# A change to a kernel

A Trainium2 kernel in Tile. Each change is traced through the code before it is run; then its result is given, and at the end why.

## The inputs

From the reference program:

~~~python
D_MODEL = 1024
BATCH = 1
SEQ = 512
DEPTH = 2
GRID_W = 64
CTX_LEN = 256
A_GROUPS = 4
A_GROUP_DIM = 128
A_WIDTH = A_GROUPS * A_GROUP_DIM
B_WIDTH = 512
CONV_WIDTH = 31
CONV_PAD = (CONV_WIDTH - 1) // 2
AB_IN = A_WIDTH + 2 * B_WIDTH
AB_MIX = A_WIDTH + B_WIDTH
C_HEADS = 4
C_KV_HEADS = 2
C_GROUP = C_HEADS // C_KV_HEADS
C_HEAD_DIM = 128
C_WIDTH = C_HEADS * C_HEAD_DIM
C_KV_WIDTH = C_KV_HEADS * C_HEAD_DIM
D_HEADS = 4
D_NOPE = 128
D_ROPE = 64
D_V = 128
Q_LORA = 384
KV_LORA = 256
D_WIDTH = D_HEADS * D_V
CD_IN = C_WIDTH + 2 * C_KV_WIDTH + Q_LORA + KV_LORA + D_ROPE
CD_SPLITS = [C_WIDTH, C_WIDTH + C_KV_WIDTH, C_WIDTH + 2 * C_KV_WIDTH,
             C_WIDTH + 2 * C_KV_WIDTH + Q_LORA, C_WIDTH + 2 * C_KV_WIDTH + Q_LORA + KV_LORA]
CD_MIX = C_WIDTH + D_WIDTH
Q_BLOCK = 128
ROPE_THETA = 10000.0
N_GROUPS = 4
EXPERTS_PER_GROUP = 8
N_EXPERTS = N_GROUPS * EXPERTS_PER_GROUP
TOP_K = 2
EXPERT_FF = 512
EXPERT_BLOCK = 128
N_MOD = 6
RMS_EPS = 1e-6
DEPTH_2 = 1
def setup_inputs(seed=0):
    out = dict(first_inputs(seed))
    for name, value in second_inputs(seed + 1).items():
        if name != "x":
            out[name + "_2"] = value
    return out
def setup_inputs(seed=0):
    import zlib
    import numpy as np
    out = dict(_drawn_inputs(seed))
    spreads = {}
    factors = {'ctx': 4.233,
     'norm_mix_g': 3.633,
     'conv_b': 6.257,
     'conv_norm_g': 4.451,
     'q_norm_g': 8.0,
     'k_norm_g': 8.0,
     'cq_norm_g': 8.0,
     'ckv_norm_g': 8.0,
     'w_uq': 2.687,
     'router_grp_b': 5.963,
     'router_exp_b': 7.002,
     'norm_ffn1_2': 2.935,
     'norm_mix_2': 4.056,
     'cmp_pe_k_2': 8.0,
     'cmp_pe_v_2': 3.309,
     's5_a_re_2': 64.0,
     's5_a_im_2': 17.019,
     's5_log_dt_2': 20.285,
     's5_b_re_2': 29.726,
     's5_b_im_2': 32.011,
     's5_c_re_2': 31.025,
     's5_c_im_2': 31.909,
     's5_b_glu_2': 64.0,
     'norm_ffn2_2': 3.22,
     'norm_ple_2': 52.584}
    for name, (base, spread) in spreads.items():
        noise = np.random.default_rng([zlib.crc32(name.encode()), seed]).standard_normal(out[name].shape)
        drawn = base * np.exp(spread * noise) if base else spread * noise
        out[name] = jnp.asarray(drawn.astype(out[name].dtype))
    for name, factor in factors.items():
        out[name] = (out[name] * factor).astype(out[name].dtype)
    return out
~~~

## The kernel

This version passes the check below. Parts that the changes do not touch are left out, as marked.

~~~python
from contextlib import ExitStack
from itertools import chain
import numpy as np
import concourse.bass as bass
import concourse.tile as tile
import concourse.bacc as bacc
from concourse import mybir
from concourse.bass_utils import run_bass_kernel_spmd
DT = mybir.dt
F32 = DT.float32
F32R = DT.float32r
BF = DT.bfloat16
# ... lines 13 to 17 left out
L, CL, T, D = 512, 256, 768, 1024
KD = 8
CH = 1024
EPS = 1e-6
AX = mybir.AxisListType
NE = 32
NX = 15
FIRST = (2, 2)
MANY = (8, 4)
Q_LORA, KV_LORA = 384, 256
BIG = 1 << 20
SEGS = [(0, 512), (512, 256)]
class Split:
    def __init__(self, hi, lo):
        self.hi, self.lo = hi, lo
    def __getitem__(self, ix):
        return Split(self.hi[ix], self.lo[ix])
class Tiles:
    def __init__(self, n, first):
        self.n, self.parts = n, [first]
# ... lines 38 to 42 left out
class Kernel:
    def __init__(self, tc, A):
        self.tc, self.nc, self.A = tc, tc.nc, A
        self.n = 0
        self.live = []
        self.fenced, self.behind, self.last_raw, self.in_turn = 0, [], None, False
        self.pe_turn, self.pe_last = False, None
    def uid(self, s):
        self.n += 1
        return f"{s}_{self.n}"
    def spread(self, g):
        if g is not None and next(g, self) is not self:
            self.live.append(g)
    def tick(self):
        self.live = [g for g in self.live if next(g, self) is not self]
# ... lines 58 to 71 left out
    def split_tile(self, pool, shape, tag, bufs=None):
        kw = {} if bufs is None else {"bufs": bufs}
        return Split(pool.tile(shape, F32R, name=self.uid(tag + "h"), tag=tag + "h", **kw),
                     pool.tile(shape, F32R, name=self.uid(tag + "l"), tag=tag + "l", **kw))
    def turn_of(self, rings):
        at = rings[0][2][0] % sum(r[1] for r in rings)
        rings[0][2][0] += 1
        for pool, n, _, *tag in rings:
            if at < n:
                return (pool, *tag)
            at -= n
    def raw(self, src, queue=None):
        pool, *tag = self.turn_of(self.rings)
        t = pool.tile([128, CH], F32, name=self.uid("raw"), tag=(tag or ["raw"])[0])
# ... lines 86 to 91 left out
        with ExitStack() as st:
            ins = self.behind.pop(0) if self.behind else None
# ... lines 94 to 110 left out
    def fence(self):
        self.fenced = 3
    def blocks(self, src):
        total = src.shape[1]
        for o in range(0, total, CH):
            n = min(CH, total - o)
            w = self.weight(src[:, o:o + n])
            for b in range(0, n, 128):
                yield w[:, b:b + 128]
# ... lines 120 to 125 left out
        mm(ps, a.hi, b.hi, start=start, stop=False)
        mm(ps, a.hi, b.lo, start=False, stop=False)
        mm(ps, a.lo, b.hi, start=False, stop=stop)
# ... lines 129 to 132 left out
        return self.psum.tile([128, 512], F32, name=self.uid("ps"), tag=tag, bufs=self.banks[tag])
    def linear(self, blocks, X, kt, nt, segs, evac, lead=0, prek=None, each=None):
        nt = list(nt)
        while nt:
            ns, nt = (nt[:lead], nt[lead:]) if lead else (nt[:1], nt[1:])
            pss = [[self.bank() for _ in segs] for _ in ns]
# ... lines 139 to 146 left out
            lead = 0
# ... lines 148 to 163 left out
        ps = self.bank(tag)
# ... lines 165 to 179 left out
    def rows(self, r, q, tag="mm"):
# ... lines 181 to 186 left out
    def normed(self, dst, k, x, r, segs, gains, shifts, pool):
        nc = self.nc
        t = pool.tile([128, x.shape[-1]], F32, name=self.uid("nt"), tag="tmp", bufs=2)
        for i, (o, c) in enumerate(segs):
            s = slice(o, o + c)
            nc.vector.scalar_tensor_tensor(t[:, s], x[:, s], gains[i], r[:, s], op0=ALU.mult, op1=ALU.mult)
            hi, lo = dst.hi[:, k, s], dst.lo[:, k, s]
            if shifts is None:
                nc.scalar.activation(hi, t[:, s], AF.Copy)
                nc.vector.tensor_tensor(lo, t[:, s], hi.bitcast(F32), ALU.subtract)
            else:
                nc.scalar.activation(hi, t[:, s], AF.Identity, bias=shifts[i])
                nc.vector.scalar_tensor_tensor(lo, t[:, s], shifts[i], hi.bitcast(F32),
                                               op0=ALU.add, op1=ALU.subtract)
    def gained(self, dst, k, x, gain):
        self.nc.scalar.activation(dst.hi[:, k], x, AF.Copy, scale=gain)
        self.nc.vector.scalar_tensor_tensor(dst.lo[:, k], x, gain, dst.hi[:, k].bitcast(F32), op0=ALU.mult, op1=ALU.subtract)
    def setup(self, ctx):
        tc, nc, A = self.tc, self.nc, self.A
# ... lines 206 to 209 left out
        self.wrings = [(pool("wsp", 3), 3, [0])]
# ... lines 211 to 220 left out
        self.gcol = cst.tile([128, 10, 8], F32, name="gcol")
        nc.gpsimd.dma_start(self.gcol, A["gcol"])
# ... lines 223 to 230 left out
        for l, n in enumerate(FIRST):
# ... lines 232 to 237 left out
    def right(self, name):
        st = ExitStack()
        return st, st.enter_context(self.tc.tile_pool(name=self.uid(name), bufs=1, side="right", reuse_waits="tile"))
    def open_x(self, ctx, n):
        st, self.xp = self.right("xp")
# ... lines 243 to 249 stand in the diff
    def load_x(self):
        self.X = self.xp.tile([128, KD, T], F32, name="X", tag="X")
        for k in range(KD):
            self.nc.sync.dma_start(self.X[:, k], self.A["xT"][:, k])
    def mod_start(self, pool):
        nc, A = self.nc, self.A
# ... lines 256 to 268 left out
    def mod_parts(self, l, a, b, step=1):
# ... lines 270 to 272 left out
        ps = self.bank("mod")
        for i, n in enumerate(ns):
# ... lines 275 to 281 left out
            yield
        t = self.mp.tile([128, 512], F32, name=self.uid("modt"), tag="fold")
        nc.scalar.activation(t, ps, AF.Copy)
        p2 = self.bank()
        for b in range(4):
            nc.tensor.matmul(p2[:, 2 * m * b:2 * m * b + 2 * m], t[:, 128 * b:128 * b + 128], self.sel[:, :2 * m],
                             start=True, stop=True)
        v = lambda u: u[:, l].rearrange("p (n b) j -> p b n j", b=4)[:, :, a:a + step * (m - 1) + 1:step]
        nc.vector.tensor_tensor(v(self.mod), p2[:, :8 * m].rearrange("p (b n j) -> p b n j", b=4, j=2),
# ... lines 291 to 295 left out
    def gain(self, pool, l, part, g, ks=slice(0, 8)):
        n = ks.stop - ks.start
        t = pool.tile([128, n, 2], F32, name=self.uid("gain"))
        self.nc.vector.scalar_tensor_tensor(t, self.mod[:, l, part * 8 + ks.start:part * 8 + ks.stop], 1.0,
                                            self.gcol[:, g, ks].unsqueeze(2).to_broadcast([128, n, 2]),
# ... lines 301 to 303 left out
        nc, V = self.nc, self.nc.vector
# ... lines 305 to 334 left out
    def mixer0(self):
        tc, nc, A = self.tc, self.nc, self.A
        V = nc.vector
        with ExitStack() as st:
# ... lines 339 to 373 left out
            def evac(n, o, c, ps):
# ... lines 375 to 384 left out
                else:
# ... lines 386 to 388 left out
                    P = pa[0][:, n - 8, o:o + c]
# ... lines 390 to 398 left out
            W = self.blocks(A["w_in_ab"])
# ... lines 400 to 440 left out
            W = self.blocks(A["w_out_ab"])
            W = chain([next(W) for _ in range(16)], W)
# ... lines 443 to 469 left out
        V = self.nc.vector
        tt = v.shape[1]
        m = pool.tile([128, tt], F32, name=name + "m")
        V.tensor_reduce(m, v, axis=AX.X, op=ALU.max)
# ... lines 474 to 478 left out
        V.tensor_reduce(i, t, axis=AX.X, op=ALU.min)
# ... lines 480 to 483 left out
        nc, V = self.nc, self.nc.vector
# ... lines 485 to 489 left out
        ps = self.bank()
# ... lines 491 to 496 left out
    def router(self, l, lt, pool, p2, n_tok):
        nc = self.nc
        V = nc.vector
        tt = n_tok // 128
# ... lines 501 to 512 left out
        m1, i1, o1 = self.first_max(pool, es, 8, "a")
        V.scalar_tensor_tensor(es, o1, -1e30, es, op0=ALU.mult, op1=ALU.add)
        m2, i2, o2 = self.first_max(pool, es, 8, "b")
        ex = mk("ex", tt)
# ... lines 517 to 529 left out
        ps = self.bank()
# ... lines 531 to 536 left out
        V.tensor_reduce(rg, eg, axis=AX.X, op=ALU.add)
        V.reciprocal(rg, rg)
        den = mk("den", tt)
        V.tensor_scalar(den, ex, 1.0, None, op0=ALU.add)
# ... lines 541 to 551 left out
        V.tensor_reduce(pos, ox, axis=AX.X, op=ALU.add)
# ... lines 553 to 555 left out
    def places(self, l, pool, tt):
        V = self.nc.vector
        oh, pos, _, cnt = self.choice
# ... lines 559 to 565 left out
        V.tensor_reduce(rank, gt, axis=AX.X, op=ALU.add)
        oxr, rk = mk("ox", tt, 2, NE), mk("rk", tt, 2)
        V.tensor_tensor(oxr, oh, rank.unsqueeze(1).unsqueeze(1).to_broadcast([128, tt, 2, NE]), ALU.mult)
        V.tensor_reduce(rk, oxr, axis=AX.X, op=ALU.add)
        g, gi, odd, slot = mk("g", tt, 2), mk("gi", 2, tt, 2, dt=I32), mk("odd", 2, tt, 2), mk("slot", tt, 2)
        V.tensor_scalar(g, rk, float(n1), 0.0, op0=ALU.subtract, op1=ALU.max)
# ... lines 572 to 583 left out
        V.scalar_tensor_tensor(g, g, 128.0, pos, op0=ALU.add, op1=ALU.is_le)
        V.scalar_tensor_tensor(slot, odd[:, 0], 64.0, pos, op0=ALU.mult, op1=ALU.add)
        V.scalar_tensor_tensor(slot, g, float(BIG), slot, op0=ALU.mult, op1=ALU.add)
# ... lines 587 to 589 left out
        V = self.nc.vector
# ... lines 591 to 595 left out
        V.tensor_reduce(f, gt, axis=AX.X, op=ALU.add)
# ... lines 597 to 602 left out
        V.scalar_tensor_tensor(self.cap, self.cap, 128.0, light, op0=ALU.add, op1=ALU.add)
# ... lines 604 to 612 left out
        V = nc.vector
        tt = n_tok // 128
        n, m = rhs.shape[-1] // 3, rhs.shape[-1]
        ps = self.bank()
# ... lines 617 to 633 left out
        nc, V = self.nc, self.nc.vector
# ... lines 635 to 645 left out
        V.tensor_tensor_scan(pos, one, ok, 0.0, op0=ALU.mult, op1=ALU.add)
# ... lines 647 to 655 left out
        at = f("xat", 1)
        V.memset(at, 0.0)
        self.more = (lst, xl, at)
    def overflow(self, l, n_tok, h2d, Yd, p2, x):
        tc, nc = self.tc, self.nc
        V = nc.vector
        tt = n_tok // 128
        lst, xl, at = self.more
        oh, pos, v3, _ = self.choice
        nb = nc.values_load(xl[:, 0:1], min_val=0, max_val=NX)
# ... lines 666 to 706 left out
    eys = 2
    ahead = (24, 24)
    def moe(self, l, n_tok, fg, side_work):
        tc, nc, A = self.tc, self.nc, self.A
        V = nc.vector
        X = self.X
        tt = n_tok // 128
        segs = [s for s in SEGS if s[0] < n_tok]
        h2d = self.dram.tile([n_tok, D], F32, name=f"h2d{l}")
        Yd = self.dram.tile([2 * n_tok, D], F32, name=f"yd{l}")
        with ExitStack() as st:
            self.psums(st, mm=3, dn=2, tp=3)
            pool = st.enter_context(tc.tile_pool(name=f"moe{l}", bufs=1, reuse_waits="tile"))
            xg0 = pool.tile([128, D], F32, name="xg0")
            nc.gpsimd.memset(xg0, 0.0)
            with ExitStack() as st1:
                self.rings.append((st1.enter_context(tc.tile_pool(name=f"raw{l}", bufs=self.more_raw[l], reuse_waits="tile")), self.more_raw[l], None))
                wsp, n = self.wrings[0][:2]
                self.rings += [(wsp, n, None, "wh"), (wsp, n, None, "wl")]
                with ExitStack() as st2:
                    p2 = st2.enter_context(tc.tile_pool(name=f"moeh{l}", bufs=1, reuse_waits="tile"))
# ... lines 728 to 776 left out
                    def token_major():
                        for t in range(tt):
                            i = 0 if t < 4 else 1
                            for b in range(2):
                                hr = p2.tile([128, 512], F32, name=self.uid("hr"), tag="hr", bufs=self.hrs)
# ... lines 782 to 786 left out
                                if self.xshift is not None:
                                    nc.scalar.activation(hr, ps, AF.Copy, scale=q[:, t:t + 1])
                                elif 2 * t + b < self.quick:
                                    V.scalar_tensor_tensor(hr, ps, q[:, t:t + 1], sh, op0=ALU.mult, op1=ALU.add)
                                else:
                                    nc.scalar.activation(hr, ps, AF.Copy, scale=q[:, t:t + 1])
                                    nc.gpsimd.tensor_tensor(hr, hr, sh, ALU.add)
                                put_back.append(nc.sync.dma_start(h2d[128 * t:128 * t + 128, 512 * b:512 * b + 512], hr).ins)
                    self.router(l, lt, pool, p2, n_tok)
                    oh, pos, v3, _ = self.choice
                    n1 = FIRST[l] + MANY[l]
                    nb = 1 + MANY[l] + (NE - n1) // 2
                    def lists(name, one_hot, place, bufs):
                        n = one_hot.shape[-1]
                        rhs = p2.tile([128, tt, 2, 3 * n + n % 2], F32R, name=name + "rhs")
# ... lines 802 to 806 left out
                        return self.slots(pool, p2, place, rhs, n_tok, name, bufs)
                    one, place, none = [p2.tile([128, tt, 2], F32, name=x) for x in ("fone", "fplace", "fnone")]
# ... lines 809 to 814 left out
                    self.behind = [None] * self.ahead[l] + put_back[1::2]
                    with tc.issue_after(self.tok_last):
                        placed = self.places(l, p2, tt)
                    later = lists("s", *placed, 4)
                    self.order_list(l, pool, p2)
                    srow, stok, swt = [lambda b, x=x, y=y: y[:, b - 1:b] if b else x for x, y in zip(first, later)]
                turn = [0]
                for i in range(nb - 1 - MANY[l]):
                    turn += [1 + i] * (i < MANY[l]) + [1 + MANY[l] + i]
                pair = n1 - 2 * (1 + MANY[l])
                ranks = lambda b: [0, 1] if b == 0 else [b + 1] if b <= MANY[l] else [2 * b + pair, 2 * b + pair + 1]
# ... lines 826 to 832 stand in the diff
                        x = xg[e % 3]
                        nc.gpsimd.indirect_dma_start(
                            out=x, out_offset=None, in_=h2d,
                            in_offset=bass.IndirectOffsetOnAxis(ap=stok(turn[e]), axis=0),
                            bounds_check=n_tok - 1, oob_is_err=False)
                        ex.append(self.expert(p2, l, [self.ranked_expert(l, r) for r in ranks(turn[e])], x))
                        next(ex[e])
                    def put(e, y):
                        ysc.append(nc.gpsimd.indirect_dma_start(
                            out=Yd, out_offset=bass.IndirectOffsetOnAxis(ap=srow(turn[e]), axis=0),
                            in_=y, in_offset=None, bounds_check=2 * n_tok - 1, oob_is_err=False))
                        for s in ysc[:-1]:
                            tc.declare_no_dep(ysc[-1].ins, s.ins, reason="distinct rows")
                    toks = self.acc[:, :n_tok]
# ... lines 847 to 853 stand in the diff
                            V.scalar_tensor_tensor(YS.lo[:, o], pss[b], w, YS.hi[:, o].bitcast(F32), op0=ALU.mult, op1=ALU.subtract)
                        tokf = p2.tile([128, 1], F32, name=self.uid("tokf"), tag="tokf", bufs=2)
# ... lines 856 to 867 stand in the diff
                    def add_rows():
                        Yv = Yd.rearrange("(t p j) d -> t p j d", p=128, j=2)
                        ys = []
                        for t in range(tt):
                            ys.append(p2.tile([128, 2, D], F32, name=self.uid("yr"), tag="yr", bufs=2))
                            nc.gpsimd.dma_start(ys[t], Yv[t])
                        yield
                        for t, y in enumerate(ys):
                            V.tensor_tensor(y[:, 0], y[:, 0], y[:, 1], ALU.add)
                            for b in range(2):
# ... lines 878 to 881 left out
                                for k in range(4):
                                    xs = X[:, 4 * b + k, 128 * t:128 * t + 128]
                                    V.scalar_tensor_tensor(xs, ps[:, 128 * k:128 * k + 128], self.mcol(l, 5, 4 * b + k, 0 if t < 4 else 1),
# ... lines 885 to 891 stand in the diff
                    nc.gpsimd.memset(xg[2], 0.0)
                    for e in range(nb):
                        if e == 0:
                            with tc.issue_after(last.ins), tc.issue_after(after_q):
                                next(ex[e])
                        else:
                            if e == own[1]:
                                self.hook, self.pe_turn = (1, rows), True
                            next(ex[e])
                        if e + 1 < nb:
                            start(e + 1)
# ... lines 903 to 910 stand in the diff
                                if e == own[0]:
                                    next(rows)
                        next(ex[e])
                        if e == 2:
                            with tc.issue_after(self.split_last):
                                self.extra(pool)
                            z = p2.tile([128, 2, D], F32, name="zero", tag="yr", bufs=2)[:, 0]
                            nc.gpsimd.memset(z, 0.0)
                            for i in own:
                                put(i, z)
                        if e == self.pause:
                            self.overflow(l, n_tok, h2d, Yd, p2, xg[(e + 2) % 3])
                            self.pe_last = None
# ... lines 924 to 936 stand in the diff
                        self.pe_turn = False
                        return adds
                    sums = [self.bank() for _ in segs]
                    x2 = []
                    for k in adds:
                        if k % 2 == 0:
                            x2 += list(p2.tile([128, 2, D], F32, name=self.uid("x2"), tag="yr", bufs=2).rearrange("p a b -> a p b"))
# ... lines 944 to 956 stand in the diff
        if self.hook:
            for _ in range(self.hook[0]):
                next(self.hook[1], None)
    def pe(self, f, *a, **kw):
        with ExitStack() as st:
            if self.pe_turn and self.pe_last:
                st.enter_context(self.tc.issue_after(self.pe_last))
            i = f(*a, **kw).ins
        self.pe_last = i
        return i
    def group_sums(self, banks, lhs, xs, segs, j):
        for ps, (o, c) in zip(banks, segs):
            for g, x in enumerate(xs):
                self.pe(self.nc.tensor.matmul, ps[32 * g:32 * g + 32, :c], lhs(4 * j + g), x[:, o:o + c], start=j == 0, stop=j == 1,
                        tile_position=(0, 32 * g))
    def group_cols(self, pool, banks, segs, m, ps, tag, bufs):
        nc = self.nc
        sel = pool.tile([128, m], F32, name="qsel")
        for i in range(m):
# ... lines 976 to 985 stand in the diff
        return w.rearrange("(p k) f -> p k f", p=128)
    def expert(self, pool, l, es, x, queue=None):
        nc = self.nc
        mm = lambda *a, **kw: self.pe(nc.tensor.matmul, *a, **kw)
        XT = pool.tile([128, KD, 128], F32, name=self.uid("xt"), tag="xt", bufs=2)
        xv = x.rearrange("p (d k) -> p k d", k=KD)
        for b in range(2):
# ... lines 993 to 996 left out
            if self.xshift is not None:
                self.split_last = nc.vector.tensor_tensor(d, v, self.xshift[:, 4 * b:4 * b + 4].unsqueeze(2).to_broadcast([128, 4, 128]),
                                                          ALU.add).ins
            elif b:
                self.split_last = nc.vector.tensor_copy(d, v).ins
            else:
                nc.scalar.activation(d, v, AF.Copy)
        yield
        parts = [(slice(0, 128), {})] if len(es) == 1 else [(slice(c, c + 64), {"tile_position": (0, c)}) for c in (0, 64)]
        h = pool.tile([128, 512], F32, name=self.uid("eh"), tag="eh", bufs=2)
        for name in ("exp_w_gate", "exp_w_up"):
            ps = self.bank()
            wv = [self.ew(name, l, e) for e in es]
            for c in range(4):
                ws = [self.raw(v[:, 2 * c:2 * c + 2], queue) for v in wv]
                for k in range(2):
                    for (s, kw), w in zip(parts, ws):
                        mm(ps[s], XT[:, 2 * c + k, s], w[:, 512 * k:512 * k + 512],
                           start=c == 0 and k == 0, stop=c == 3 and k == 1, **kw)
                self.hooked()
# ... lines 1017 to 1020 left out
            yield
        HT = pool.tile([128, 4, 128], F32, name=self.uid("ht"), tag="ht", bufs=2)
        ps = self.bank("tp")
# ... lines 1024 to 1027 left out
        pss = [self.bank("dn") for _ in range(2)]
        wv = [self.ew("exp_w_down", l, e) for e in es]
        for k in range(4):
            ws = [self.raw(v[:, k], queue) for v in wv]
# ... lines 1032 to 1037 stand in the diff
        for b in range(2):
            self.nc.scalar.activation(y[:, 512 * b:512 * b + 512], pss[b], AF.Copy, scale=wt)
        return y
    def rope_into(self, pool, x, cos, sin, half, tag="sw"):
        nc = self.nc
        sw = pool.tile([128, L], F32, name=self.uid("sw"), tag=tag, bufs=2)
        for b in range(0, 128, half):
            nc.scalar.activation(sw[b:b + half], x[b ^ half:(b ^ half) + half], AF.Copy)
# ... lines 1046 to 1048 left out
    def part_norm(self, pool, xs, gains, width):
# ... lines 1050 to 1052 left out
        for i, x in enumerate(xs):
# ... lines 1054 to 1066 left out
    def attention(self, ctx, sums):
        tc, nc, A = self.tc, self.nc, self.A
        V = nc.vector
        X = self.X
# ... lines 1071 to 1073 left out
        with ExitStack() as st:
            pa = st.enter_context(tc.tile_pool(name="at", bufs=1, reuse_waits="tile"))
            new_k = lambda tag="kc", bufs=2, p=pa: self.split_tile(p, [128, T], tag, bufs)
            new_v = lambda tag="vc", bufs=2, p=pa: self.split_tile(p, [128, 6, 128], tag, bufs)
            K2, V2 = [new_k() for _ in range(2)], [new_v() for _ in range(2)]
            CQ = self.split_tile(pa, [128, 3, L], "cq")
            CKV = self.split_tile(pa, [128, 2, T], "ckv")
            KR = self.split_tile(pa, [128, T], "kr")
            hg = pa.tile([128, 7], F32, name="hg")
            nc.gpsimd.dma_start(hg, A["hgain"])
            with ExitStack() as s2:
# ... lines 1085 to 1093 left out
                W = self.blocks(A["w_in_cd"])
# ... lines 1095 to 1205 left out
                self.X = X = self.xp.tile([128, 12, L], F32, name="X", tag="X")
# ... lines 1207 to 1213 left out
    def attend(self, pool, dst, scale, qk, V):
        nc = self.nc
        for hf in range(2):
            PT = self.split_tile(pool, [128, 6, 256], "pt", 3)
            for t in range(2):
# ... lines 1219 to 1227 left out
                P = pool.tile([128, T], F32, name=self.uid("P"), tag="P", bufs=3)
# ... lines 1229 to 1231 left out
                nc.scalar.activation(P, P, AF.Copy, scale=mx[:, 3:4])
# ... lines 1233 to 1243 left out
    def norm_rows(self, dst):
        q = self.rsq(self.acc_sums(L), D)
        self.rows(dst, q)
        return q
    def right_h(self, ctx):
        st, pool = self.right("hp")
        ctx.callback(st.close)
        return self.split_tile(pool, [128, KD, L], "H")
    late = 4
    def final_rows(self, dst, dst2, sums):
        V = self.nc.vector
        s = self.small.tile([128, 2, 4], F32, name="fs")
        V.tensor_copy(s, sums[:, :8].rearrange("p (t m) -> p m t", m=2))
        r1 = self.rsq(s[:, 0], D)
        t = self.small.tile([128, 4], F32, name="fr")
        V.tensor_tensor(t, s[:, 1], r1, ALU.mult)
        V.tensor_tensor(t, t, r1, ALU.mult)
        r2 = self.rsq(t, D)
        V.tensor_tensor(r2, r2, r1, ALU.mult)
        self.rows(dst2, r2)
        self.rows(dst, r1)
    def ffn(self, g, w13, w2, adds=None):
        tc, nc, A, X = self.tc, self.nc, self.A, self.X
        V = nc.vector
        with ExitStack() as st:
            self.psums(st, **(dict(mm=8) if adds is None else dict(mm=5, tp=2, sm=1)))
            pool = st.enter_context(tc.tile_pool(name=self.uid("ffn"), bufs=1, reuse_waits="tile"))
            H = self.right_h(st)
            G = Tiles(16, self.split_tile(pool, [128, 16, L], "G"))
            r = self.acc[:, :L]
            gn = self.gcol[:, g]
            sl = ExitStack()
            if adds is not None:
# ... lines 1277 to 1283 stand in the diff
                nc.gpsimd.tensor_tensor(gs[:, :, 1], self.gcol[:, 4], self.gcol[:, 4], ALU.mult)
                sums = self.bank("sm")
                squares = []
            pend = {}
            def made(k):
                next(adds)
                self.gained(H, k, X[:, k, :L], gn[:, k:k + 1])
                x2 = lead.tile([128, L], F32, name=self.uid("x2"), tag="x2", bufs=4)
                nc.scalar.activation(x2, X[:, k, :L], AF.Square)
# ... lines 1293 to 1303 stand in the diff
                self.gained(H, k, X[:, k, :L], gn[:, k:k + 1])
                if k == self.late:
                    self.norm_rows(r)
            def each(n):
                if n == 0 and adds is not None:
# ... lines 1309 to 1318 stand in the diff
                    V.tensor_tensor(s, ps, r, ALU.mult)
                    nc.scalar.activation(s, s, AF.Silu)
                    pend[0] = s
                else:
                    s = pend[0]
# ... lines 1324 to 1333 stand in the diff
                    self.drain()
            else:
                self.linear(W, H, KD, range(2, 32), [(0, L)], evac)
            G.more(self.split_tile(st.enter_context(tc.tile_pool(name=self.uid("ffn"), bufs=1, reuse_waits="tile")), [128, 6, L], "G2"))
            self.linear(W, H, KD, range(32, 44), [(0, L)], evac)
# ... lines 1339 to 1341 left out
            self.linear(self.blocks(A[w2]), G, 22, range(8), [(0, L)], res)
    def cmul(self, orr, oi, ar, ai, br, bi, t, eng=None):
        tt = (eng or self.nc.vector).tensor_tensor
# ... lines 1345 to 1351 left out
        nc, V = self.nc, self.nc.vector
# ... lines 1353 to 1356 left out
        V.tensor_scalar(k, y, 1.4426950408889634, 12582912.0, op0=ALU.mult, op1=ALU.add)
# ... lines 1358 to 1365 left out
        V.tensor_scalar(k, k, 127.0, None, op0=ALU.add)
        V.tensor_copy(ki, k)
        V.tensor_scalar(ki, ki, 23, None, op0=ALU.logical_shift_left)
# ... lines 1369 to 1373 left out
        nc, V = self.nc, self.nc.vector
# ... lines 1375 to 1394 left out
    def s5_params(self):
        nc, A, p = self.nc, self.A, self.s5p
        V = nc.vector
# ... lines 1398 to 1400 left out
        are, aim = par[:, 0], par[:, 1]
# ... lines 1402 to 1405 left out
        ex = self.exp_exact(p, x2, "ex")
# ... lines 1407 to 1443 left out
        yield
# ... lines 1445 to 1451 left out
        for m in range(1, 6):
            yield
# ... lines 1454 to 1462 left out
    def s5_tables(self, pool):
        nc = self.nc
        V, P = nc.vector, nc.gpsimd
# ... lines 1466 to 1476 left out
        P.memset(Bd, 0.0)
        for h in range(2):
# ... lines 1479 to 1484 stand in the diff
            f = lambda i: pw[:, i, :, t4].rearrange("p k t -> p t k").unsqueeze(3).to_broadcast([128, 4, 9, 16])
            g = lambda i: bc[:, 2 + i, t4].unsqueeze(2).to_broadcast([128, 4, 9, 16])
            self.cmul(VV[:, 0], VV[:, 1], g(0), g(1), f(0), f(1), tv, P)
# ... lines 1488 to 1493 stand in the diff
            ps = self.bank()
            for i in range(2):
# ... lines 1496 to 1499 left out
            nc.scalar.activation(KA[:, 112:], ps[:, :128], AF.Copy)
            nc.sync.dma_start(kd[q], KA)
            yield
            for hf in range(2):
                ts = slice(4 * q + 2 * hf, 4 * q + 2 * hf + 2)
                WT = mk("WT", 2, 2, 8, 16)
# ... lines 1506 to 1511 stand in the diff
                    for t in range(2):
                        c = 256 * i + 128 * t
                        nc.tensor.transpose(ps[:, c:c + 128], WT[:, i, t].rearrange("p j i -> p (j i)"), self.ident)
                WO = mk("WO", 512)
                nc.scalar.activation(WO, ps, AF.Copy)
                nc.sync.dma_start(wd[q, :, hf], WO)
    def s5(self, pool, U, YT):
        tc, nc = self.tc, self.nc
        V, P, D = nc.vector, nc.gpsimd, nc.sync
# ... lines 1521 to 1523 left out
        def tables(q):
            VV, WO, MG = mk("VV", 8, 128), mk("WO", 2, 512, bufs=2), mk("MG", 8, 128)
            D.dma_start(WO, wd[q])
            D.dma_start(VV, vd[q])
            for j in range(8):
                D.dma_start(MG[16 * j:16 * j + 16], kd[q].rearrange("(g i) c -> i g c", i=16)[:, :, 112 - 16 * j:240 - 16 * j])
# ... lines 1530 to 1534 left out
        yield
        for q in range(4):
# ... lines 1537 to 1548 left out
            nc.scalar.activation(R.rearrange("p i t c -> p (i t c)"), ps, AF.Copy)
            yield
# ... lines 1551 to 1557 left out
            yield
# ... lines 1559 to 1585 left out
        nc, V, P = self.nc, self.nc.vector, self.nc.gpsimd
# ... lines 1587 to 1602 left out
        self.nc.scalar.activation(dst.hi, src, AF.Copy, scale=f)
        self.nc.vector.scalar_tensor_tensor(dst.lo, src, f, dst.hi.bitcast(F32), op0=ALU.mult, op1=ALU.subtract)
    def s5_out(self, pool, YT, MS):
        nc, V = self.nc, self.nc.vector
        YS = self.split_tile(pool, [128, 4, L], "ys")
# ... lines 1608 to 1617 left out
        nc, A = self.nc, self.A
        V = nc.vector
# ... lines 1620 to 1636 left out
        nc, A = self.nc, self.A
        V = nc.vector
        ps = self.bank("cp")
# ... lines 1640 to 1648 left out
        ps = self.bank("cp")
# ... lines 1650 to 1653 left out
        ps = self.bank("cp")
# ... lines 1655 to 1667 left out
    def mixer2(self):
        tc, nc, A = self.tc, self.nc, self.A
        V = nc.vector
        X = self.X
        ud = self.dram.tile([512, 512], F32, name="ud")
        with ExitStack() as st:
            with ExitStack() as s1:
# ... lines 1675 to 1686 left out
                with ExitStack() as s2:
# ... lines 1688 to 1722 left out
                    W = self.blocks(A["w_in_2"])
# ... lines 1724 to 1732 left out
                    pss = [self.bank() for _ in range(4)]
# ... lines 1734 to 1770 left out
        V = self.nc.vector
# ... lines 1772 to 1811 left out
    def nsa(self, pool, Q, KS, VN, VC, PC, gates, cm, ib, M, side, comp):
        nc = self.nc
        V, mm = nc.vector, nc.tensor.matmul
        scores = lambda: self.psum.tile([128, 2, 512], F32, name=self.uid("sc"), tag="s", bufs=2)
        for t in self.torder:
# ... lines 1817 to 1819 left out
            for g in range(2):
                O = self.bank("o")
                for br in range(2):
# ... lines 1823 to 1826 left out
                    for i in range(2):
# ... lines 1828 to 1834 left out
                        P = pool.tile([128, 2, 512], F32, name=self.uid("nP"), tag="nP", bufs=4)
# ... lines 1836 to 1853 left out
                    for kt in range(t + 1):
                        ps = self.bank("tp")
                        for j in range(4):
                            d, o = dg[j // 2], ps[:, 128 * j:128 * j + 128]
                            P = Ps[j // 2][:, j % 2, 128 * kt:128 * kt + 128]
# ... lines 1859 to 1881 left out
        tc, nc, A = self.tc, self.nc, self.A
        V = nc.vector
        X = self.X
# ... lines 1885 to 1917 left out
    def run(self):
        tc = self.tc
        with ExitStack() as ctx:
# ... lines 1921 to 1926 left out
            adds = self.moe(1, L, 3, self.s5_params())
# ... lines 1928 to 1946 left out
def arrays(i):
    f = np.float32
    a = {}
    xt = np.concatenate([i["x"][0], i["ctx"][0]], axis=0).T
# ... lines 1951 to 2056 left out
def kernel(**inputs):
    a = arrays(inputs)
    nc = bacc.Bacc("TRN2", target_bir_lowering=False, num_devices=1)
    A = {k: nc.dram_tensor(k, v.shape, F32, kind="ExternalInput").ap() for k, v in a.items()}
    A["out_0_dram"] = nc.dram_tensor("out_0_dram", (128, KD, L), F32, kind="ExternalOutput").ap()
# ... lines 2062 to 2066 left out
~~~

## The check

Each version is built for the chip and then run in the instruction-level simulator with its race detector on. The run must end, and the outputs must be finite and agree with the reference within bounds. A version can fail by a data race, a semaphore race, a deadlock, NaN or inf, wrong values, a read of memory that it has not written, or a refusal by the build. The simulator fills memory that was never written with NaN and refuses most reads of bytes that still belong to an earlier tile. Tile gives a tile its slot at its first write; tiles of one tag take their slots in the order in which the code first writes them, while other ready work may be reordered; a deadlock over slots is found when the kernel is built.

## Change 1, to the kernel above

~~~diff
--- before.py
+++ after.py
@@ -243,7 +243,8 @@
         s2, p = self.right("rt")
         self.rwg = p.tile([128, n, KD, 36], F32, name="rwg")
         self.rwc = p.tile([128, n, 36], F32, name="rwc")
-        self.own = p.tile([128, L], F32R, name="own") if n == 1 else None
+        self.own = p.tile([128, L], F32R, name="own", tag="own") if n == 1 else None
+        self.rtp = p
         st.callback(s2.close)
         self.close_x, self.close_rt = st.close, s2.close
         ctx.callback(st.close)
@@ -826,7 +827,7 @@
                 ysc = []
                 with ExitStack() as st2:
                     p2 = st2.enter_context(tc.tile_pool(name=f"moee{l}", bufs=1, reuse_waits="tile"))
-                    xg = [xg0] + [p2.tile([128, D], F32, name=f"xg{i}") for i in (1, 2)]
+                    xg = [xg0] + [p2.tile([128, D], F32, name=f"xg{i}", tag=f"xg{i}") for i in (1, 2)]
                     ex = []
                     self.in_turn = True
                     def start(e):
@@ -847,7 +848,12 @@
                     nc.gpsimd.iota(toks, pattern=[[1, n_tok]], base=0, channel_multiplier=0, allow_small_or_imprecise_dtypes=True)
                     def own_parts(e, pss, own):
                         w = swt(turn[e])
-                        YS = self.split_tile(self.turn_of(self.wrings)[0] if is_last else p2, [128, CH], "w" if is_last else "ys", None if is_last else 1)
+                        if e == own[0]:
+                            YS = self.split_tile(p2, [128, CH], "ys", 1)
+                        elif len(segs) == 1:
+                            YS = self.split_tile(self.turn_of(self.wrings)[0], [128, CH], "w")
+                        else:
+                            YS = Split(*[p2.tile([128, CH], F32R, name=self.uid("ys"), tag=f"xg{i}") for i in (1, 2)])
                         for b in range(2):
                             o = slice(512 * b, 512 * b + 512)
                             nc.scalar.activation(YS.hi[:, o], pss[b], AF.Copy, scale=w)
@@ -856,12 +862,14 @@
                         V.tensor_copy(tokf, stok(turn[e]))
                         V.tensor_scalar(own, toks, tokf, None, op0=ALU.is_equal)
                         return YS, own
-                    def add_own(YS, own):
+                    def add_own(*blocks):
+                        parts = [(y, own) for YS, own in blocks for y in (YS.hi, YS.lo)]
                         for k in range(KD):
                             for i, (o, c) in enumerate(segs):
                                 ps = self.bank("tp")
-                                for j in (YS.hi, YS.lo):
-                                    self.pe(nc.tensor.matmul, ps[:, :c], j[:, 128 * k:128 * k + 128], own[:, o:o + c], start=j is YS.hi, stop=j is YS.lo)
+                                for j, (y, own) in enumerate(parts):
+                                    self.pe(nc.tensor.matmul, ps[:, :c], y[:, 128 * k:128 * k + 128], own[:, o:o + c],
+                                            start=j == 0, stop=j == len(parts) - 1)
                                 xs = X[:, k, o:o + c]
                                 V.scalar_tensor_tensor(xs, ps[:, :c], self.mcol(l, 5, k, i), xs, op0=ALU.mult, op1=ALU.add)
                             yield k
@@ -885,7 +893,6 @@
                                                            xs, op0=ALU.mult, op1=ALU.add)
                                 yield
                     own = range(nb - 2, nb)
-                    is_last = False
                     rows = add_rows()
                     start(0)
                     last = V.memset(xg[1], 0.0)
@@ -903,8 +910,7 @@
                         if e:
                             pss = next(ex[e - 1])
                             if e == own[1]:
-                                o1 = self.own or p2.tile([128, n_tok], F32R, name="own", tag="own")
-                                adds = add_own(*own_parts(e - 1, pss, o1))
+                                mine = own_parts(e - 1, pss, self.own or p2.tile([128, n_tok], F32R, name="own", tag="ey", bufs=self.eys))
                                 self.hook = (2 if tt > 4 else 1, rows)
                             else:
                                 put(e - 1, self.rows_of(p2, pss, swt(turn[e - 1])))
@@ -924,13 +930,17 @@
                         if e >= 4:
                             for _ in range(2):
                                 next(side_work, None)
-                    for _ in chain(rows, adds, side_work):
+                    for _ in chain(rows, side_work):
+                        pass
+                    later_adds = len(segs) == 1
+                    adds = add_own(mine) if later_adds else iter(())
+                    self.hook = (2, adds)
+                    pss = next(ex[nb - 1])
+                    for _ in adds:
                         pass
                     self.hook = None
-                    pss = next(ex[nb - 1])
-                    is_last = later_adds = len(segs) == 1
-                    o1 = self.own if later_adds else p2.tile([128, n_tok], F32R, name="own2", tag="own")
-                    adds = add_own(*own_parts(nb - 1, pss, o1))
+                    last = own_parts(nb - 1, pss, self.own or p2.tile([128, n_tok], F32R, name="own2", tag="ey", bufs=self.eys))
+                    adds = add_own(last) if later_adds else add_own(mine, last)
                     self.in_turn = False
                     del self.rings[1:]
                     if later_adds:
@@ -944,13 +954,12 @@
                         a = nc.scalar.activation(x2[k][:, :n_tok], X[:, k, :n_tok], AF.Square)
                         if k % 4 == 3:
                             self.group_sums(sums, lambda k: self.ones.to_broadcast([128, 32]), x2[k - 3:], segs, k // 4)
-                    self.tail = [a.ins]
-                    self.fence()
                     self.pe_turn = False
                     ps = self.bank()
-                    self.group_cols(p2, sums, segs, 1, ps, "eh", 2)
+                    a = self.group_cols(p2, sums, segs, 1, ps, "eh", 2)
                     s = self.cst.tile([128, 1, tt], F32, name=self.uid("sums"))
-                    V.tensor_copy(s[:, 0], ps[:, :tt])
+                    self.tail = [a, V.tensor_copy(s[:, 0], ps[:, :tt]).ins]
+                    self.fence()
         return s
     hook = None
     def hooked(self):
@@ -976,10 +985,11 @@
             nc.vector.tensor_reduce(sel[:, i:i + 1], self.ident[:, i:128:32], axis=AX.X, op=ALU.add)
         for b, (o, c) in zip(banks, segs):
             t = pool.tile([128, 512], F32, name=self.uid("qs"), tag=tag, bufs=bufs)
-            nc.scalar.activation(t[:, :c], b[:, :c], AF.Copy)
+            a = nc.scalar.activation(t[:, :c], b[:, :c], AF.Copy).ins
             for i in range(0, c, 128):
                 q = m * ((o + i) // 128)
                 nc.tensor.matmul(ps[:, q:q + m], t[:, i:i + 128], sel, start=True, stop=True)
+        return a
     def ew(self, name, l, e):
         w = self.A[name]
         w = w[l, e] if isinstance(e, int) else w[l, e].rearrange("a d f -> (a d) f")
@@ -1032,6 +1042,7 @@
             for b in range(2):
                 for (s, kw), w in zip(parts, ws):
                     mm(pss[b][s], HT[:, k, s], w[:, 512 * b:512 * b + 512], start=k == 0, stop=k == 3, **kw)
+            self.hooked()
         yield pss
     def rows_of(self, pool, pss, wt):
         y = pool.tile([128, D], F32, name=self.uid("ey"), tag="ey", bufs=self.eys)
@@ -1277,7 +1288,7 @@
                 lead = sl.enter_context(tc.tile_pool(name="ffnl", bufs=1, reuse_waits="tile"))
                 gn = lead.tile([128, KD], F32, name="gg")
                 V.tensor_tensor(gn, self.gcol[:, 4], self.gcol[:, 5], ALU.mult)
-                r0 = lead.tile([128, L], F32, name="r0")
+                r0 = []
                 gs = lead.tile([128, KD, 32], F32, name="gs")
                 nc.gpsimd.memset(gs, 0.0)
                 nc.gpsimd.memset(gs[:, :, 0], 1.0)
@@ -1293,11 +1304,15 @@
                 squares.append(x2)
             def summed(k):
                 if k % 4 == 3:
+                    self.pe_turn = True
                     self.group_sums([sums], lambda k: gs[:, k], squares[k - 3:k + 1], [(0, L)], k // 4)
+                    self.pe_turn = False
             def prek(k):
                 if adds is not None:
                     for j in ([0, 1] if k == 0 else [k + 1] if k + 1 < KD else []):
                         made(j)
+                    if k == KD - 1:
+                        ahead.extend(next(W) for _ in range(8))
                     if k:
                         summed(k - 1)
                     return
@@ -1309,10 +1324,13 @@
                     summed(KD - 1)
                     ps = self.bank("tp")
                     self.group_cols(lead, [sums], [(0, L)], 2, ps, "x2", 4)
-                    self.final_rows(r0, r, ps)
-                    for j in range(KD):
-                        x = X[:, j, :L]
-                        V.scalar_tensor_tensor(x, x, self.gcol[:, 4, j:j + 1], r0, op0=ALU.mult, op1=ALU.mult)
+                    r0.append(self.rtp.tile([128, L], F32, name="r0", tag="own"))
+                    self.final_rows(r0[0], r, ps)
+            def normed_x():
+                for j in range(KD):
+                    yield
+                    x = X[:, j, :L]
+                    V.scalar_tensor_tensor(x, x, self.gcol[:, 4, j:j + 1], r0[0], op0=ALU.mult, op1=ALU.mult)
             def evac(n, o, c, ps):
                 if n % 2 == 0:
                     s = pool.tile([128, L], F32, name=self.uid("fs"), tag="tmp", bufs=2)
@@ -1324,10 +1342,12 @@
                     V.tensor_tensor(s, ps, s, ALU.mult)
                     V.tensor_tensor(s, s, r, ALU.mult)
                     self.split(G[:, n // 2], s)
-            W = self.blocks(A[w13])
+            W, ahead = self.blocks(A[w13]), []
             self.linear(W, H, KD, range(2), [(0, L)], evac, lead=2, prek=prek, each=each)
             sl.close()
+            W = chain(ahead, W)
             if adds is not None:
+                self.spread(normed_x())
                 with ExitStack() as s1:
                     self.spread(self.s5_tables(s1.enter_context(tc.tile_pool(name="s5t", bufs=1, reuse_waits="tile"))))
                     self.linear(W, H, KD, range(2, 32), [(0, L)], evac)
@@ -1479,6 +1499,7 @@
             r = slice(64 * h, 64 * h + 64)
             P.tensor_copy(Bd[r, :, :, 16 * h:16 * h + 16], B[r])
         yield
+        yield
         for q in range(4):
             t4 = slice(4 * q, 4 * q + 4)
             VV = mk("VV", 2, 4, 9, 16)
@@ -1488,6 +1509,7 @@
             P.tensor_scalar(VV[:, 1], VV[:, 1], -1.0, None, op0=ALU.mult)
             for i in range(2):
                 nc.sync.dma_start(vd[q, :, 4 * i:4 * i + 4], VV[:, i, :, 1:9].rearrange("p t k o -> p t (k o)"))
+            yield
             yield
             KA = mk("KA", 240)
             P.memset(KA[:, :112], 0.0)
@@ -1506,6 +1528,7 @@
                 f = lambda i: pwr[:, i, :, ts].rearrange("p k t -> p t k").unsqueeze(3).to_broadcast([128, 2, 8, 16])
                 g = lambda i: B[:, i, ts].unsqueeze(2).to_broadcast([128, 2, 8, 16])
                 self.cmul(WT[:, 0], WT[:, 1], g(0), g(1), f(0), f(1), tv[:, 0:2, 0:8], P)
+                yield
                 yield
                 ps = self.bank()
                 for i in range(2):
~~~

### Trace

1. The diff, hunk by hunk:
 - `open_x`: `own` gets tag "own", and its pool is kept as `self.rtp`.
 - `moe`: `xg1` and `xg2` get tags "xg1" and "xg2", in pool `p2` with bufs=1.
 - `own_parts`: three sources for `YS`: tag "ys"; ring "w" (tags "wh", "wl"); tags "xg1"/"xg2".
 - `add_own`: takes several blocks and accumulates them all into one "tp" bank.
 - `is_last` is removed. The first one-hot comes from `self.own` or tag "ey".
 - Tail of `moe`: for one segment `mine` is added through the hook during the last down projection; for two segments `mine` and `last` are added together.
 - `self.tail` and the fence move behind `group_cols`, which now returns `a`.
 - `expert`: `self.hooked()` is called once per k of the down projection.
 - `ffn`: `r0` moves to tag "own" of `rtp`; 8 blocks are fetched ahead; normalising X becomes the spread generator `normed_x`.
 - `s5_tables`: extra `yield`s.

2. Trip numbers. For l=0: n_tok=768, tt=6, `segs` has two entries. n1 = 2+8 = 10 and nb = 1+8+(32-10)//2 = 20, so the outer `own = range(nb - 2, nb)` is 18, 19. For l=1: n_tok=512, one segment, n1=6, nb = 1+4+13 = 18, and outer `own` is 16, 17.

3. Which branch does `own_parts` take at each call? The header is `def own_parts(e, pss, own):`. Its third parameter is the one-hot tile, as `V.tensor_scalar(own, toks, tokf, None, op0=ALU.is_equal)` shows. The new line `if e == own[0]:` stands inside this function, so `own` there is the tile and not the outer range. `own[0]` is then partition 0 of a [128, n_tok] tile, an access pattern, and it is compared with an integer. Nothing printed makes such a comparison true, so the branch with tag "ys" is not taken even when e is 18. Forming the slice issues no instruction, so it adds no access.

4. First call for l=0. In trip e=19, `e == own[1]` in `moe` uses the range and holds, so `mine = own_parts(e - 1, ...)` runs with e=18. The test fails and `len(segs) == 1` is false, so the else branch makes two [128, 1024] F32R tiles, `.hi` in tag "xg1" and `.lo` in tag "xg2". Each tag has bufs=1. The sizes match the old occupants: 1024 × 4 = 4096 bytes per partition.

5. Can this first call get those slots? The last gather is started in trip 18 by `start(e + 1)`, into `xg[19 % 3]` = `xg[1]`. `start` runs `next(ex[e])`, which traces the transposes of x up to the expert's first yield. The gather into `xg[2]` was for e=17. Trip 19 starts nothing new, since `e + 1 < nb` is false. The old tiles' readers are therefore traced before `mine`, and the slots can be released. This call is satisfiable, apart from the overflow at `self.pause`, whose value is not printed.

6. Who reads `mine` for l=0? `later_adds` is false, so `adds = add_own(mine) if later_adds else iter(())` is empty. The hook during `next(ex[nb - 1])` calls `next` on an empty iterator with default None and issues nothing. No matmul reads `mine` before the second call.

7. Second call for l=0: `last = own_parts(nb - 1, pss, ...)` with e=19. The else branch is taken again, and two more tiles are asked for in "xg1" and "xg2". Their first writes are `nc.scalar.activation(YS.hi[:, o], ...)` into "xg1" and the `V.scalar_tensor_tensor(YS.lo[:, o], ...)` into "xg2". Each tag has one slot, still held by `mine`. The slot becomes free only after every accessor of `mine`.

8. Can those accessors run first? They come from `add_own(mine, last)`. For k=0, segment 0, `parts` is mine.hi, mine.lo, last.hi, last.lo, in one group with `start=j == 0` and `stop=j == len(parts) - 1`. The first two matmuls can run. The third reads `last.hi`, which is unwritten because its slot belongs to `mine.hi`. `mine.hi` is read again for segment 1 and for k=1 through k=7, in `y[:, 128 * k:128 * k + 128]`.

9. Could the scheduler lift all reads of `mine` ahead? They go through `self.pe`, which under `pe_turn` chains each behind the previous one by `issue_after(self.pe_last)`. `pe_turn` was set in trip 19 and is cleared only after the sums, so mine.hi for k=7 is behind last.hi for k=0. The cycle is: write of last.hi → release of mine.hi → mine's k=7 matmuls → last.hi's k=0 matmul → write of last.hi. The X update on VectorE also takes each "tp" result only after the group's last matmul, so bank reuse orders it likewise. The cycle is closed, and it is one over slots.

10. The one-hots for l=0: `own` and `own2` use tag "ey" with `eys = 2`, 3072 bytes inside a 4096-byte slot. With no `rows_of` after `mine` in the printed loop, two slots hold both. That place closes by `bufs=self.eys`.

11. The l=1 side. Both calls take ring "w" because the first test is false there too. `mine` then holds one of 3 "wh" and one of 3 "wl" slots, which `raw` also uses through `self.rings`. Its adds are issued from the down projection's hook and drained by `for _ in adds`, before `last` rewrites `self.own`. Whether the raw tiles can all pass `mine` rests on left-out lines; l=0 is built in the same kernel and its cycle does not depend on this.

12. `r0`: it takes tag "own" of `rtp` in `each(0)`. `prek(6)` calls `made(7)`, so all eight `next(adds)` that read `self.own` are traced before it. `normed_x` begins with a yield and is spread after the lead `linear`, so `r0[0]` exists before its first read. That closes.

13. `ahead`: at k=7, 8 blocks are taken from `W` and chained back before the rest. Whether the lead pass has by then taken its own 16 blocks lies in left-out lines of `linear`. `self.tail` now uses the returned `a`, which is an instruction via `.ins`, and `a` is assigned on every trip of `group_cols`. That closes.

14. Weighing. The shadowed name in `if e == own[0]` sends both blocks of layer 0 to the single slots "xg1" and "xg2", while both blocks must be live for the joint accumulation. That holds on every schedule and is found when slots are assigned, before any simulation. The uncertain places, `ahead` and the "w" ring, come later or are unseen. The forecast is a deadlock over slots at build.

Verdict before the run: it deadlocks (chance of passing: 4 in 100).

### Result

The version deadlocked.

~~~text
DeadlockException: Deadlock detected!
Tile raw_1234_6482 (needed by I-6483, InstDMACopy from kernel.py::97) is waiting for a slot of tag 'raw' of pool 'wraw' (bufs=5); all of that tag's slots are held by raw_1177_6019, raw_1199_6177, raw_1211_6266, raw_1217_6325, raw_1228_6414.
Tile ys_1124_5811 (needed by I-5813, InstActivation from kernel.py::859) is waiting for a slot of tag 'xg1' of pool 'moee0' (bufs=1); all of that tag's slots are held by ys_1096_5688.
If the tiles on a line above must be live at the same time, raise bufs= for their tag or give some of them another tag.
  line 2085, in kernel: with tile.TileContext(nc, schedule_with_timeline_sim=True) as tc:
~~~

## Trying a fix

Steps 3 and 7 to 9 found it: `ys_1124_5811`, the hi part of `last`, waits for the one 'xg1' slot of 'moee0', held by `ys_1096_5688`, the hi part of `mine`. Renaming the shadowing parameter lets `if e == own[0]` test the range; the 'wraw' line likely follows from this stall.

~~~diff
--- before.py
+++ after.py
@@ -847,5 +847,5 @@
                     toks = self.acc[:, :n_tok]
                     nc.gpsimd.iota(toks, pattern=[[1, n_tok]], base=0, channel_multiplier=0, allow_small_or_imprecise_dtypes=True)
-                    def own_parts(e, pss, own):
+                    def own_parts(e, pss, hot):
                         w = swt(turn[e])
                         if e == own[0]:
@@ -861,6 +861,6 @@
                         tokf = p2.tile([128, 1], F32, name=self.uid("tokf"), tag="tokf", bufs=2)
                         V.tensor_copy(tokf, stok(turn[e]))
-                        V.tensor_scalar(own, toks, tokf, None, op0=ALU.is_equal)
-                        return YS, own
+                        V.tensor_scalar(hot, toks, tokf, None, op0=ALU.is_equal)
+                        return YS, hot
                     def add_own(*blocks):
                         parts = [(y, own) for YS, own in blocks for y in (YS.hi, YS.lo)]
~~~

For l=0, e=18 now takes tag "ys" and e=19 takes "xg1" and "xg2", so all four parts can be live in the joint sum. The "ys" tiles need 8192 bytes per partition, as before the change, while the 3072 bytes of the old "own" tag are gone. For l=1 only `last` takes a "w" slot. The remaining risk is the eight blocks fetched ahead, which depend on left-out lines of `linear`; it weighs little. Chance of passing: 87 in 100.

The patched version passed the check.

The pass confirms that the shadowing name was the fault: with the rename alone, every tile finds a slot and the outputs agree with the reference. The forecast's doubt about the `ahead` blocks, which rested on left-out lines of `linear`, did not come true in this check. The patch cures the fault and gives up neither an overlap nor a part of the change; the patched version was not run on a chip.

## Why change 1 failed

By Python's scoping, a parameter hides an outer variable of the same name throughout the function body. By Tile's rule, a slot is released only after all accessors of its tile. Before the change `own_parts` made no test on `own`, so the hidden range did no harm, and each block was added alone: in layer 0 the adds of the first were drained before the second asked for the single "ys" slots.

On a chip. The build stops while the instructions are being ordered, so no program exists and nothing reaches a chip.

The trace in hindsight. Step 3 decided it, by resolving `own` to the parameter, and steps 7 to 9 built the cycle on "xg1"; these steps hold. The numbers recount: nb = 20 and 18, the final layer-0 gather goes to `xg[1]`, a YS tile takes 4096 bytes per partition, a layer-0 one-hot 3072. Steps 5, 11 and 13 left the value of `self.pause`, the "w" ring and the `ahead` blocks to lines not printed. The patched version leaves `self.pause` and `ahead` untouched and passed, so for this check both are sound. In layer 1 it sends `mine` to "ys", so the pass says nothing of two blocks in the "w" ring. The "raw" wait was not predicted; it is gone with the cycle, which bears out that it only followed from it.

To carry over. When a change adds a test on an outer name inside a nested function, check whether a parameter hides that name. Then count, per tag, the tiles that a joint accumulation group keeps live against `bufs`.
